# A change to a kernel

A Trainium2 kernel in raw Bass for eight cores. Each change is traced through the code before it is run; then its result is given, and at the end why.

## The inputs

From the reference program:

~~~python
D_MODEL = 1024
BATCH = 1
SEQ = 512
DEPTH = 2
D_MIX = D_MODEL
GLA_HEADS = 4
GLA_DK = 64
GLA_DV = 128
GLA_WIDTH = GLA_HEADS * GLA_DV
GLA_KEY_WIDTH = GLA_HEADS * GLA_DK
GLA_GATE_RANK = 16
GLA_GATE_TEMP = 16.0
GLA_CHUNK = 64
MLA_HEADS = 4
MLA_NOPE = 128
MLA_ROPE = 64
MLA_QK = MLA_NOPE + MLA_ROPE
MLA_DV = 128
MLA_WIDTH = MLA_HEADS * MLA_DV
MLA_Q_RANK = 256
MLA_KV_RANK = 128
ROPE_THETA = 10000.0
Q_BLOCK = 128
EPS = 1e-6
IN_SPLITS = (GLA_KEY_WIDTH, GLA_KEY_WIDTH, GLA_WIDTH, GLA_GATE_RANK, GLA_WIDTH,
             MLA_Q_RANK, MLA_KV_RANK, MLA_ROPE, MLA_WIDTH)
D_IN = sum(IN_SPLITS)
DEPTH_2 = 1
HEAD_DIM = 64
DIL_GROUPS = ((128, 1), (512, 4), (2048, 16))
N_GROUPS = 3
HEADS_PER_GROUP = 4
N_ATTN_HEADS = N_GROUPS * HEADS_PER_GROUP
ATTN_W = N_ATTN_HEADS * HEAD_DIM
ATTN_OUT_W = HEADS_PER_GROUP * HEAD_DIM
BLK = 128
SGU_CHUNK = 128
SGU_GROUPS = 4
SGU_W = 512
SGU_GROUP_W = SGU_W // SGU_GROUPS
N_BRANCH = 2
MEM_LEN = 256
MEM_HEADS = 4
def setup_inputs(seed=0):
    out = dict(first_inputs(seed))
    for name, value in second_inputs(seed + 1).items():
        if name != "x":
            out[name + "_2"] = value
    return out
def setup_inputs(seed=0):
    import zlib
    import numpy as np
    out = dict(_drawn_inputs(seed))
    spreads = {}
    factors = {'b_gla_gate': 8.0,
     'gla_norm_g': 4.099,
     'mla_q_norm_g': 8.0,
     'mla_kv_norm_g': 8.0,
     'q_head_g': 8.0,
     'k_head_g': 8.0,
     'g_mix_2': 6.139,
     'b_gate_2': 3.853,
     'g_sgu_2': 8.0,
     'g_cross_2': 8.0,
     'g_mem_2': 8.0,
     'g_ffn_2': 11.857}
    for name, (base, spread) in spreads.items():
        noise = np.random.default_rng([zlib.crc32(name.encode()), seed]).standard_normal(out[name].shape)
        drawn = base * np.exp(spread * noise) if base else spread * noise
        out[name] = __import__('jax').numpy.asarray(drawn.astype(out[name].dtype))
    for name, factor in factors.items():
        out[name] = (out[name] * factor).astype(out[name].dtype)
    return out
~~~

## The kernel

This version passes the check below. Parts that the changes do not touch are left out, as marked.

~~~python
from contextlib import ExitStack
import numpy as np
import concourse.bass as bass
from concourse import mybir
ALU = mybir.AluOpType
ACT = mybir.ActivationFunctionType
F32 = mybir.dt.float32
F32R = mybir.dt.float32r
I32 = mybir.dt.int32
U32 = mybir.dt.uint32
AX_X = mybir.AxisListType.X
N_CORES = 8
P = 128
S = 512
D = 1024
T = S // P
DK = D // P
KB = 1024
EPS = 1e-6
NEG = -3.0e38
PAD_SCORE = -1.0e30
DEPTH = 2
GH, GDK, GDV, GCH = 4, 64, 128, 64
NCH = S // GCH
MH, NOPE, ROPE, MDV = 4, 128, 64, 128
QK = NOPE + ROPE
QR_RANK, KV_RANK = 256, 128
COL_QK, COL_V, COL_LR, COL_GG, COL_C, COL_MG = 0, 512, 1024, 1040, 1552, 2000
# ... lines 29 to 34 stand in the diff
OWN_ROWS = slice(P - OWN, P)
HALVES = (slice(0, OWN), OWN_ROWS)
DIRECT = ('q2', 'u', 'g', 'bs', 'ba', 'wo2', 'qc', 'oc', 'gu', 'dn')
AW = 768
SGW = 512
# ... lines 40 to 46 stand in the diff
FFW = 256
FFN = FF // FFW
STAGES = 4
HRING = 6
RRING = 3
# ... lines 52 to 57 left out
EARLY_SLOTS = 4
RING_SLOTS = 12
OWN_RING = 4
# ... lines 61 to 63 left out
LOOK = 4
LOOK_DVE = 3
LOOK_DVE_OWN = 4
# ... lines 67 to 91 left out
def weight_units():
    units, blocks = [], {}
    def stream(key, pieces, row0, k_tiles, n, per=2):
        ids = []
        for k0 in range(0, k_tiles, per):
# ... lines 97 to 99 left out
        blocks[key] = ids
# ... lines 101 to 110 left out
        for part_, r in (("wog", 0), ("wom", 512)):
# ... lines 112 to 133 left out
    for part_ in range(1, 3):
# ... lines 135 to 153 left out
        self.known, self.value = known, {}
        self.marks, self.readers, self.bank, self.units = {}, {}, {}, {}
# ... lines 156 to 161 left out
        self.counts, self.sems, self.engine = counts, sems, engine
        self.seen, self.last = {}, (None, 0)
    def wait_ge(self, sem, value):
        if value > self.seen.get(id(sem), 0):
            self.engine.wait_ge(sem, value)
            self.seen[id(sem)] = value
    def mark(self, sem, *key, frees=None, by=1):
        name, value = self.counts.add(sem, (sem,) + key, by)
        self.last = (self.sems[name], value)
        if frees is not None:
            self.counts.readers.setdefault(frees, []).append(self.counts.marks[(sem,) + key])
        return by
    def raises(self, key, frees=None):
        return self.sems[key[0]], self.mark(*key, frees=frees)
def program(nc, ctx, known, a, out):
    c = Counts(known)
    sems = {name: ctx.enter_context(nc.semaphore(name)) for name in SEMAPHORES}
    def done(*key):
        if known is None:
            return None, 0
        name, value = known.marks[key]
        return sems[name], value
    def at(*key):
        return done(*key)[1]
    def sb(name, shape, dt=F32):
        return ctx.enter_context(nc.sbuf_tensor(name, shape, dt))
    ident = sb("ident", [P, P])
# ... lines 189 to 211 left out
    def place(name, shape, at, dt=F32):
# ... lines 213 to 220 left out
    a_hl = place("a_hl", [P, 2, DK, S], A_AT, F32R)
    a_hi, a_lo = a_hl[:, 0], a_hl[:, 1]
    xn = place("xn", [P, T, D], 0)
# ... lines 224 to 304 left out
    SS, RS, RV, RT = 0, 32, 64, 128
    DEN, NMX, RD = 160, 200, 240
    MX2, LSE, AL, SUM2, SLOPE, HEAD_SHIFT = 280, 300, 320, 340, 350, 360
    MEM_SS, MEM_RS, SV_SS, SV_RS, OWN_SS, OWN_RS, OWN_REST = 370, 374, 378, 380, 382, 384, 386
# ... lines 309 to 323 left out
        ps = ps[:, (k % 2) * 2 * P:(k % 2 + 1) * 2 * P]
# ... lines 325 to 348 left out
    units, blocks = weight_units()
    n_units = len(units)
# ... lines 351 to 377 left out
    EARLY = FIRST + 1
    slot_sem.append(IN_FFN)
    slot_sem += [LAST + s for s in range(EARLY_SLOTS)]
    slot_sem[IN_FFN + 1] = TEMP + 1
    IN_RINGS = EARLY + EARLY_SLOTS
# ... lines 383 to 391 left out
    joins = {0: [(s, None, n_units) for s in range(RRING)]
# ... lines 393 to 411 left out
        joins[u_] = [tuple(joining)]
# ... lines 413 to 415 left out
    first_ffn = blocks[("gu", 0)][0][0]
    joins[first_ffn + JOIN_C] = [(s, ("psum_ready", "vc", 2, 1), n_units) for s in
                                 [LAST + half_ + s_ for s_ in range(half_)] + [IN_RINGS + s_ for s_ in range(2 * (HRING - OWN_RING), RING_SLOTS)]]
    for u_, *joining in (
            (first_ffn + JOIN_A, TEMP, ("psum_ready", "bs", 1), n_units),
            (first_ffn + JOIN_A + 1, TEMP + 2, ("psum_ready", "wo2", 1), n_units),
            (first_ffn + JOIN_B, IN_FFN, ("psum_ready", "cs"), n_units),
            (first_ffn + JOIN_B + 1, IN_FFN + 3, ("psum_ready", "cpT"), n_units),
# ... lines 424 to 430 stand in the diff
        slot, event, last_unit = free.pop(0)
        slot_of.append(slot)
        freed_by.append(event)
        free.append((slot, ("w_used" if u in direct else "w_split", u), last_unit))
    def slot_semaphore(n):
        return f"w_raw{n}" if n < FIRST + RING_SLOTS - T else f"load_x{n - (FIRST + RING_SLOTS - T)}"
    def raw_view(u):
        kk, n, _ = units[u]
# ... lines 439 to 447 left out
    for i, (_, name, n) in enumerate(GAINS):
# ... lines 449 to 452 left out
    def gain(name, k):
        return gains[:, row[name] + k:row[name] + k + 1]
    def gains_of(name, n, k=0):
        return gains[:, row[name] + k:row[name] + k + n].unsqueeze(2).to_broadcast([P, n, OWN])
    def own_tiles(ps, n=4):
# ... lines 458 to 464 left out
    def _(engine):
        pe = Engine(c, sems, engine)
        holder, count, done_units, ring = [None] * 8, [0], [0], list(range(8))
        def take(key):
            b = ring[count[0] % len(ring)]
            count[0] += 1
            if holder[b] is not None:
                for reader in (known.readers[holder[b]] if known else []):
                    pe.wait_ge(sems[reader[0]], reader[1])
            holder[b] = key
            c.bank[key] = b
            return psum[:, b, :]
        def skip(n):
            count[0] += n
        def ready(key):
            c.units[key] = done_units[0]
            return pe.mark("psum_ready", *key)
        def transposes(key, pieces, dst_n=P):
            ps = take(key)
            for j, (src, off) in enumerate(pieces):
                n_part, n_free = src.shape[0], src.shape[1]
# ... lines 486 to 492 stand in the diff
            k = 0
            for u, kk in blocks[key]:
                pe.wait_ge(*done("w_split", u))
                wh, wl = (unit_view(r, u, kk, n) for r in (w_hi, w_lo))
                for j in range(kk):
                    if x_key is not None:
                        pe.wait_ge(*done(*x_key, k0 + k))
                    for m in outs:
                        if m not in banks:
                            banks[m] = take(key + (m,))
                        if mode == "tok":
                            xh, xl = sel(hi[:, k0 + k, :], m), sel(lo[:, k0 + k, :], m)
                            pairs = [(xh, wh[:, j, :]), (xh, wl[:, j, :]), (xl, wh[:, j, :])]
                            ps = banks[m][:, 0:n]
                        else:
                            f = slice(m * P, min((m + 1) * P, n))
                            if m in needed:
                                xh, xl = needed_columns(hi[:, k0 + k, :]), needed_columns(lo[:, k0 + k, :])
                            else:
                                xh, xl = hi[:, k0 + k, cols], lo[:, k0 + k, cols]
                            pairs = [(wh[:, j, f], xh), (wh[:, j, f], xl), (wl[:, j, f], xh)]
                            ps = banks[m][0:f.stop - f.start, 0:cols.stop - cols.start]
                            if m in needed:
                                ps = by_six(banks[m][0:f.stop - f.start, :])
                        for i, (lhs, rhs) in enumerate(pairs):
                            ins = nc.tensor.matmul(ps, lhs, rhs, start=(first and k == 0 and i == 0),
                                                   stop=(final and k == total - 1 and i == 2))
                        last = k == total - 1
                        if last and m == outs[-1]:
                            done_units[0] += 1
                        if last:
                            ins.then_inc(sems["psum_ready"], ready(key + (m,)))
                    k += 1
                if k < total:
# ... lines 527 to 534 stand in the diff
                    total = sum(kk for _, kk in blocks[key])
                    k = 0
                    for u, kk in blocks[key]:
                        pe.wait_ge(*done("w_split", u))
                        wh, wl = (unit_view(r, u, kk, 512) for r in (w_hi, w_lo))
                        for j in range(kk):
                            if x_key is not None:
                                pe.wait_ge(*done(*x_key, k0 + k))
                            xh, xl = (x_tile(s_[:, k0 + k, :], t) for s_ in (hi, lo))
                            nc.tensor.matmul(ps, xh, wh[:, j, :], start=(k == 0), stop=False)
# ... lines 545 to 571 stand in the diff
                for k in range(DK):
                    by_vector = l == 0 and t < T - 1
                    if (t == T - 1 or by_vector) and k == 0:
                        pe.wait_ge(sems["xn"], at("xn", nm, t))
                    if k == (0 if t < T - 1 else DK // 2) and not by_vector:
                        pe.wait_ge(sems["xn_act"], at("xn_act", nm, t))
                    if len(banks) <= k // 2:
# ... lines 579 to 581 left out
                    if t % 2 == 1 and k % 2 == 1:
                        ins.then_inc(sems["psum_ready"], ready(("hT", nm, half_, k // 2)))
        def product_by_halves(key, l, n, hi, lo, sel, turned_behind):
            for half_ in range(2):
                banks, k = {}, 0
                for i, (u, kk) in enumerate(blocks[key]):
                    pe.wait_ge(*done("w_split", u))
                    wh, wl = (unit_view(r, u, kk, n) for r in (w_hi, w_lo))
                    for j in range(kk):
                        pe.wait_ge(*done("x_split", ("norm", l), half_, k))
                        for m in (2 * half_, 2 * half_ + 1):
# ... lines 593 to 599 left out
                            if k == DK - 1:
                                if m == T - 1:
                                    done_units[0] += 1
                                ins.then_inc(sems["psum_ready"], ready(key + (m,)))
# ... lines 604 to 611 left out
        pe.wait_ge(sems["const"], at("const", "ident"))
        pe.wait_ge(sems["load_gains"], at("load_gains"))
        transposes(("gains",), [(g_rows[0:NROW, :], 0)])
        for l in range(DEPTH):
            nm = ("norm", l)
            t0 = FIRST_TILE[l]
            if l == 0:
                half_transposes(l, 0)
            sel, needed = (token_tile, ()) if l == 0 else (mixed_tile, range(4))
# ... lines 621 to 630 left out
                ins.then_inc(sems["psum_ready"], ready(("logit", l, m)))
# ... lines 632 to 650 left out
                                ins.then_inc(sems["psum_ready"], ready(("gs", l, tp, par)))
# ... lines 652 to 664 left out
                    ins.then_inc(sems["psum_ready"], ready(("gu", l, tp, cc)))
# ... lines 666 to 679 left out
                                    ins.then_inc(sems["psum_ready"], ready(("go", l, tp, par)))
# ... lines 681 to 695 left out
                                        ins.then_inc(sems["psum_ready"], ready(("go", l, tp, par)))
# ... lines 697 to 740 left out
            def mla_scores(h):
                pe.wait_ge(sems["qkT"], at("qkT", l, "qr", h // 2))
                r = HALVES[h % 2]
                for tiles in (range(t0, 2), range(2, T)) if h == 0 else (range(t0, T),):
# ... lines 745 to 747 left out
                    for i, ps, n, tok in sums:
                        ins = nc.tensor.matmul(ps[:, 0:n], q_rt[r, h // 2, tok], k_rt[r, h // 2, 0:n],
                                               start=False, stop=True)
                        ins.then_inc(sems["psum_ready"], ready(("s", l, h, i)))
            def mla_turn(h):
                for i in range(t0, T):
                    pe.wait_ge(*done("probs", l, h, i))
# ... lines 755 to 757 left out
            def mla_out(h):
# ... lines 759 to 763 left out
                for j in range(T):
                    pe.wait_ge(*done("probs_t", l, h, j))
# ... lines 766 to 768 left out
                ins.then_inc(sems["psum_ready"], ready(("pv", l, h)))
            mla_scores(0)
            for h in range(MH):
                if h + 1 < MH:
                    mla_scores(h + 1)
                else:
                    between(T - 1, 6, 1)
                mla_turn(h)
# ... lines 777 to 788 stand in the diff
            total = sum(kk for _, kk in blocks[key])
            k = 0
            for u, kk in blocks[key]:
                pe.wait_ge(*done("w_raw", u))
                raw = raw_view(u).rearrange("p (k n) -> p k n", k=kk)
                for j in range(kk):
                    pe.wait_ge(*done(*wait(k)))
# ... lines 796 to 802 left out
            ins.then_inc(sems["psum_ready"], ready(key))
            c.marks[("w_used", u)] = c.marks[("psum_ready",) + key]
        def turn(key, parts, by=fold):
            ps = take(("T",) + key)
            m = 0
            for part_, n in parts:
                pe.wait_ge(*done("staged", *part_))
# ... lines 810 to 813 left out
            ins.then_inc(sems["psum_ready"], ready(("T",) + key))
        def own_transposes(nm, b):
            ps = take(("hT", nm, b))
            pe.wait_ge(sems["own_x"], at("own_x", nm, b))
            for k in range(DK // 2):
                at_ = (b * DK // 2 + k) * P
                ins = nc.tensor.transpose(ps[:, k * OWN:(k + 1) * OWN], x[OWN_ROWS, T - 1, at_:at_ + P],
                                          ident[OWN_ROWS, OWN_ROWS])
            ins.then_inc(sems["psum_ready"], ready(("hT", nm, b)))
        def own_mix(k):
# ... lines 824 to 834 stand in the diff
        for g in (1, 2, 0):
            ps = take(("ds", g))
            for pr in range(2):
                pe.wait_ge(sems["k2_copied"], at("k2_copied", 2 * g + pr))
                for hh in range(2):
                    r = slice(64 * hh, 64 * hh + 64)
                    ins = nc.tensor.matmul(ps[r, pr * KEYS:(pr + 1) * KEYS], q2[r, 2 * g + pr, :],
                                           k2[r, 2 * g + pr, :], start=True, stop=True)
            ins.then_inc(sems["psum_ready"], ready(("ds", g)))
        product(("v2n",), "tok", range(1, 3), 256, a_hi, a_lo)
        own_product(("u",), own_mix, mix_ready)
        pe.wait_ge(sems["mix_split"], at("mix_split", "run"))
# ... lines 847 to 849 left out
        ps = take(("wsT",))
        for g in range(4):
            ins = nc.tensor.transpose(ps[:, g * OWN:(g + 1) * OWN], ws[:, g, :], ident[0:OWN, 0:OWN])
        ins.then_inc(sems["psum_ready"], ready(("wsT",)))
        for b in range(4):
# ... lines 855 to 857 left out
            if b == 1:
# ... lines 859 to 864 left out
                ins.then_inc(sems["psum_ready"], ready(("mix",)))
# ... lines 866 to 875 left out
        ps = take(("dv",))
# ... lines 877 to 879 left out
        for g in range(3):
            pe.wait_ge(*done("pt2", g))
# ... lines 882 to 891 left out
        ins.then_inc(sems["psum_ready"], ready(("dv",)))
# ... lines 893 to 913 left out
        ps = take(("cs",))
# ... lines 915 to 918 left out
        ins.then_inc(sems["psum_ready"], ready(("cs",)))
# ... lines 920 to 926 left out
        ps = take(("cpv",))
# ... lines 928 to 933 left out
        ins.then_inc(sems["psum_ready"], ready(("cpv",)))
# ... lines 935 to 963 left out
    def _(engine):
        act = Engine(c, sems, engine)
        rounded, look_ahead = [0], [LOOK]
        def round_until(n):
            while rounded[0] < min(n, n_units):
                u = rounded[0]
                rounded[0] += 1
                if u in direct:
                    continue
                kk, n_, _ = units[u]
                act.wait_ge(*done("w_raw", u))
                if ring_before(u) is not None:
                    act.wait_ge(*done("w_used", ring_before(u)))
                nc.scalar.activation(w_hi[:, ring_row(u), 0:kk * n_], raw_view(u),
                    ACT.Copy).then_inc(sems["w_hi"], act.mark("w_hi", u))
        def bank_of(*key, look=None):
            if known is not None:
                round_until(known.units[key] + (look or look_ahead[0]))
# ... lines 982 to 988 stand in the diff
            nc.scalar.activation(xn[:, t, first:D], x[:, t, first:D], ACT.Copy,
                scale=st[:, RS + t:RS + t + 1]).then_inc(sems["xn_act"], act.mark("xn_act", nm, t))
        def square_half(nm, t):
            act.wait_ge(*done("x_half", nm))
            nc.scalar.activation(xn[:, t, 0:D // 2], x[:, t, 0:D // 2], ACT.Square,
                accum_out=st[:, HALF:HALF + 1]).then_inc(sems["half_squares"], act.mark("half_squares", nm))
        def square_tile(nm, t, begin=0):
            act.wait_ge(*done("x", nm, t))
# ... lines 997 to 1004 stand in the diff
                if t == tiles[0]:
# ... lines 1006 to 1011 stand in the diff
                ps = bank_of("hT", nm, half_, k // 2, look=look)
                if l > 0 and half_ == 0 and k >= GH:
# ... lines 1014 to 1024 stand in the diff
            n_q = (T - t0) * P
            first_units = [u for u, _ in blocks[("c", l)]]
            if l == 0:
                square_tile(nm, 0)
                square_tile(nm, 1)
                round_until(first_units[0] + 1)
                square_tile(nm, 2)
# ... lines 1032 to 1049 left out
            for t in range(T):
                ps = bank_of("c", l, t)
                if t == 0 and l > 0:
                    act.wait_ge(sems["y_split"], at("y_split", 0, 7))
                nc.scalar.activation(cbuf[:, t, :], ps[:, 0:C_W + RANK], ACT.Copy).then_inc(sems["c_copied"],
                    act.mark("c_copied", l, t, frees=("c", l, t)))
            for t in range(T):
                ps = bank_of("v", l, t)
                nc.scalar.activation(v_g[:, t, :], ps, ACT.Copy).then_inc(sems["v_copied"], act.mark("v_copied", l,
# ... lines 1059 to 1064 left out
            nc.scalar.activation(lr_t[:, :], ps[0:RANK, :], ACT.Copy).then_inc(sems["lr_copied"],
                act.mark("lr_copied", l, frees=("lrT", l)))
            for m in range(4):
                ps = bank_of("qk", l, m)
                if l == 0 or m >= 2:
                    nc.scalar.activation(whole(qk_t[:, m, :], l), whole(ps, l, True), ACT.Copy).then_inc(sems["qk_copied"],
                        act.mark("qk_copied", l, m, frees=("qk", l, m)))
                else:
                    for dst, src in needed_pieces(qk_t[:, m, :], ps):
                        nc.scalar.activation(dst, src, ACT.Copy).then_inc(sems["qk_copied"], act.mark("qk_copied", l,
# ... lines 1075 to 1099 left out
                    act.wait_ge(sems["psum_ready"], at("psum_ready", "s", l - 1, MH - 1, T - 1))
# ... lines 1101 to 1167 left out
            turned = ([("kn", h, k_nt) for h in range(MH)] + [("kr", m, k_rt) for m in range(2)]
                      + [("qn", 0, q_nt), ("qn", 1, q_nt), ("qr", 0, q_rt), ("qn", 2, q_nt), ("qn", 3, q_nt),
                         ("qr", 1, q_rt)])
            for what, h, dst in turned:
# ... lines 1172 to 1174 left out
                scale = gain((what[0] + "_head_g", l), 0) if what[1] == "n" else 1.0
                n_tok = S if what[0] == "k" else n_q
                nc.scalar.activation(dst[:, h, 0:n_tok], ps[:, 0:n_tok], ACT.Copy, scale=scale).then_inc(sems["qkT"],
# ... lines 1178 to 1188 left out
            def turn(h, j):
                ps = bank_of("pT", l, h, j)
                seen = slice((max(j, t0) - t0) * P, n_q)
                nc.scalar.activation(probs_t[:, j, seen], ps[:, seen],
                    ACT.Copy).then_inc(sems["probs_t"], act.mark("probs_t", l, h, j, frees=("pT", l, h, j)))
            def normalise_last(h):
                col = RD + h * T + T - 1
                act.wait_ge(sems["one_over"], at("one_over", l, h, T - 1))
                nc.scalar.activation(probs[:, h % 2, T - 1, :], probs[:, h % 2, T - 1, :], ACT.Copy,
                    scale=st[:, col:col + 1]).then_inc(sems["probs_act"], act.mark("probs_act", l, h, T - 1))
# ... lines 1199 to 1201 left out
            for h in range(MH):
# ... lines 1203 to 1211 left out
                nc.scalar.activation(a_hi[:, GH + h, :], ytmp[:, h % 2, :], ACT.Copy).then_inc(sems["y_hi"],
# ... lines 1213 to 1215 left out
        def round_past(key, look):
            if known is not None:
                round_until(known.units[key] + look)
        def own_squares(nm, look):
            round_past(*look)
            act.wait_ge(sems["own_x"], at("own_x", nm, 1))
            nc.scalar.activation(own_sq[OWN_ROWS, :], x[OWN_ROWS, T - 1, :], ACT.Square,
                accum_out=st[OWN_ROWS, OWN_SS:OWN_SS + 1]).then_inc(sems["own_squares"], act.mark("own_squares", nm))
        def own_norm(nm, look):
# ... lines 1225 to 1232 stand in the diff
        for m in range(4):
            ps = bank_of("k2p", m)
            nc.scalar.activation(k2[:, 2 + m, :], ps[:, 0:KEYS], ACT.Copy).then_inc(sems["k2_copied"],
                act.mark("k2_copied", 2 + m, frees=("k2p", m)))
        for m in range(2):
            ps = bank_of("k2n", m)
            nc.scalar.activation(k2[:, m, :], ps[:, 0:KEYS], ACT.Copy).then_inc(sems["k2_copied"],
                act.mark("k2_copied", m, frees=("k2n", m)))
        ps = bank_of("T", "q2")
        nc.scalar.activation(q2[:, :, :], own_tiles(ps, 6), ACT.Copy, scale=0.125).then_inc(sems["q2_copied"],
            act.mark("q2_copied", frees=("T", "q2")))
        for t in range(2):
            ps = bank_of("v2p", t)
            nc.scalar.activation(v2[:, t, 256:AW], ps, ACT.Copy).then_inc(sems["v2_copied"],
# ... lines 1247 to 1263 left out
        for t in (1, 2):
            ps = bank_of("v2n", t)
            nc.scalar.activation(v2[:, t - 1, 0:256], ps[:, 0:256], ACT.Copy).then_inc(sems["v2_copied"],
                act.mark("v2_copied", "n", t, frees=("v2n", t)))
        ps = bank_of("sv", 0)
        nc.scalar.activation(sv[:, :], ps, ACT.Gelu_apprx_tanh).then_inc(sems["sv_gelu"],
            act.mark("sv_gelu", frees=("sv", 0)))
        ps = bank_of("T", "u")
        nc.scalar.activation(u_t[:, :, :], own_tiles(ps), ACT.Gelu_apprx_tanh).then_inc(sems["u_gelu"],
            act.mark("u_gelu", frees=("T", "u")))
        ps = bank_of("wsT")
        nc.scalar.activation(w_st[:, :, :], own_tiles(ps), ACT.Copy).then_inc(sems["wst_copied"],
# ... lines 1276 to 1289 left out
        for kp in range(4):
            ps = bank_of("mT", kp)
            for k in (2 * kp, 2 * kp + 1):
                nc.scalar.activation(m_hl[:, 0, k, :], ps[:, k % 2 * 256:k % 2 * 256 + 256], ACT.Copy,
                    scale=gain("mem", k)).then_inc(sems["m_hi"], act.mark("m_hi", k))
        ps = bank_of("dv")
# ... lines 1296 to 1304 left out
        ps = bank_of("T", "qc")
        nc.scalar.activation(qc_t[:, :, :], own_tiles(ps), ACT.Copy).then_inc(sems["qc_copied"],
            act.mark("qc_copied", frees=("T", "qc")))
        ps = bank_of("cs")
# ... lines 1309 to 1318 left out
        ps = bank_of("cpT")
        nc.scalar.activation(pct[:, :, :].rearrange("p m i -> p (m i)"), ps, ACT.Copy).then_inc(sems["pct"],
            act.mark("pct", frees=("cpT",)))
        ps = bank_of("cpv")
        nc.scalar.activation(yc[:, :, :], own_tiles(ps), ACT.Copy).then_inc(sems["yc"], act.mark("yc", frees=("cpv",)))
        own_norm("ffn", (("oc", 1), HRING))
        def put_on_stage(i, look):
            ps = bank_of("gu", i, look=look)
            before = staged[staged.index(("gu", i)) - STAGES]
            act.wait_ge(sems["psum_ready"], at("psum_ready", "T", *before))
# ... lines 1329 to 1332 left out
        for i in range(FFN):
            look = 2 if i >= FFN - 2 else HRING - 1
# ... lines 1335 to 1350 left out
        nc.scalar.activation(xn[OWN_ROWS, T - 1, 0:D // 2], xn[OWN_ROWS, T - 1, 0:D // 2], ACT.Copy,
            scale=st[OWN_ROWS, OWN_RS:OWN_RS + 1]).then_inc(sems["result_act"], act.mark("result_act"))
    @block.vector
    def _(engine):
# ... lines 1355 to 1358 left out
        def split_low(u):
            kk, n_, _ = units[u]
# ... lines 1361 to 1366 left out
        def lo_until(n):
            while split[0] < min(n, n_units):
                if on_dve[split[0]] and split[0] not in direct:
                    split_low(split[0])
                split[0] += 1
        def lo_past(key, look=None):
            if known is not None:
                lo_until(known.units[key] + (look or look_ahead[0]))
        def bank_of(*key, look=None):
            lo_past(key, look)
            dve.wait_ge(sems["psum_ready"], at("psum_ready", *key))
            return bank(key)
        def rsqrt(n, scale, sig, first=0, ss=SS, to=RS, rest=-0.5 * EPS, part_=slice(0, P)):
# ... lines 1380 to 1406 left out
        def split_lo(sig, lo, src, hi, frees=None, scalar=None):
            if scalar is None:
                v.tensor_tensor(lo, src, hi.bitcast(F32), ALU.subtract).then_inc(*dve.raises(sig, frees=frees))
            else:
                v.scalar_tensor_tensor(out=lo, in0=src, scalar=scalar, in1=hi.bitcast(F32), op0=ALU.mult,
                    op1=ALU.subtract).then_inc(*dve.raises(sig, frees=frees))
        def norm_tile(nm, t):
            rest = -0.5 * EPS
            if t == T - 1 and nm != norms[0]:
                rest = st[:, HALF + 1:HALF + 2]
                dve.wait_ge(sems["half_squares"], at("half_squares", nm))
                v.tensor_scalar(rest, st[:, HALF:HALF + 1], -0.5 / D, -0.5 * EPS, ALU.mult,
                    ALU.add).then_inc(sems["dve_step"], dve.mark("dve_step"))
            dve.wait_ge(sems["x_squares"], at("x_squares", nm, t))
            rsqrt(1, 1.0 / D, ("x_rs", nm, t), first=t, rest=rest)
            if t == T - 1:
                dve.wait_ge(*dve.last)
                v.tensor_scalar(xn[:, t, 0:D // 2], x[:, t, 0:D // 2], st[:, RS + t:RS + t + 1], None,
                    ALU.mult).then_inc(sems["xn"], dve.mark("xn", nm, t))
        def first_tile(nm, t):
            norm_tile(nm, t)
            if t < T - 1:
                dve.wait_ge(*dve.last)
                v.tensor_scalar(xn[:, t, :], x[:, t, :], st[:, RS + t:RS + t + 1], None,
                    ALU.mult).then_inc(sems["xn"], dve.mark("xn", nm, t))
        def split_half(l, half_, ks, look=None):
            nm = ("norm", l)
            for k in ks:
                ps = bank_of("hT", nm, half_, k // 2, look=-1)
                dve.wait_ge(sems["x_hi"], at("x_hi", nm, half_, k | 1))
# ... lines 1437 to 1448 stand in the diff
                v.tensor_tensor(x[:, t, b * 512:(b + 1) * 512], x[:, t, b * 512:(b + 1) * 512], ps,
                    ALU.add).then_inc(sems["dve_step"], dve.mark("dve_step", frees=key + (b, t)))
        def residual_tile(key, halves, nm, t, first=0):
            if t == first:
                dve.wait_ge(*dve.last)
            for b in halves:
                ps = bank_of(*key, b, t, look=2)
                name = ("x", nm, t) if b == 1 else ("x_half", nm) if t == T - 1 else STEP
                v.tensor_tensor(x[:, t, b * 512:(b + 1) * 512], x[:, t, b * 512:(b + 1) * 512], ps,
                    ALU.add).then_inc(*dve.raises(name, frees=key + (b, t)))
# ... lines 1459 to 1534 left out
        for l in range(DEPTH):
            nm = ("norm", l)
            t0 = FIRST_TILE[l]
# ... lines 1538 to 1551 left out
                    residual_tile(("wom", l - 1), (0, 1), nm, t)
                    norm_tile(nm, t)
                residual_tile(("wom", l - 1), (0,), nm, T - 1)
                split_half(l, 0, range(GH))
                residual_tile(("wom", l - 1), (1,), nm, T - 1)
# ... lines 1557 to 1569 left out
            dve.wait_ge(sems["psum_ready"], at("psum_ready", "hT", nm, 1, DK // 2 - 1))
# ... lines 1571 to 1669 left out
                        dve.wait_ge(sems["psum_ready"], at("psum_ready", "go", l, tp - 1, par))
# ... lines 1671 to 1756 left out
            def maxima(h):
                for i in range(t0, T):
# ... lines 1759 to 1763 left out
                    v.tensor_tensor_reduce(out=ps[:, 0:n], in0=ps[:, 0:n], in1=unseen(l, i),
                        scale=-QK ** (-0.5), scalar=-NEG, op0=ALU.add, op1=ALU.min,
# ... lines 1766 to 1782 left out
            for h in range(MH):
# ... lines 1784 to 1808 left out
                dve.wait_ge(sems["y_hi"], at("y_hi", l, GH + h))
# ... lines 1810 to 1826 left out
        def own_split(nm, b):
# ... lines 1828 to 1830 left out
            v.tensor_tensor(own_g[:, own, :], own_tiles(ps, DK // 2), gains_of(nm, DK // 2, b * DK // 2),
                ALU.mult).then_inc(sems["own_gained"], dve.mark("own_gained", nm, b, frees=("hT", nm, b)))
# ... lines 1833 to 1844 left out
        def put_on_stage(key, n=512, look=None):
            ps = bank_of(*key, look=look)
            before = staged.index(key) - STAGES
            if before >= 0:
                last_turn = ("T", "q2") if staged[before][0] == "q2" else ("T",) + staged[before]
# ... lines 1850 to 1863 stand in the diff
        look_ahead[0] = LOOK_DVE_OWN
        put_on_stage(("q2", 0), 384)
        put_on_stage(("q2", 1), 384)
        dve.wait_ge(sems["load_mem"], at("load_memory"))
# ... lines 1868 to 1879 left out
        for g in (1, 2, 0):
            ps = bank_of("ds", g)
            for pr in range(2):
                tile = 2 * g + pr
                dve.wait_ge(*dve.last)
                v.scalar_tensor_tensor(out=p2[:, tile, :], in0=dist[:, g, :], scalar=st[:, SLOPE + tile:SLOPE + tile + 1],
                    in1=ps[:, pr * KEYS:(pr + 1) * KEYS], op0=ALU.mult, op1=ALU.add).then_inc(sems["attn_bias"],
# ... lines 1887 to 1931 left out
        ps = bank_of("mix")
# ... lines 1933 to 1943 left out
        ps = bank_of("dp", 2)
# ... lines 1945 to 1976 left out
        ps = bank_of("cs")
# ... lines 1978 to 1990 left out
        for i in range(FFN):
            if i + 1 < FFN:
                lo_past(("gu", i + 1), 2 if i + 2 == FFN else None)
            look = (2 if i == FFN - 2 else 1) if i >= FFN - 2 else LOOK_DVE_OWN
# ... lines 1995 to 1997 left out
                dve.wait_ge(sems["psum_ready"], at("psum_ready", "dn", i - 3, 1))
# ... lines 1999 to 2016 left out
    def _(engine):
# ... lines 2018 to 2029 left out
        def lo_until(n):
            while split[0] < min(n, n_units):
                u = split[0]
                split[0] += 1
                if on_dve[u]:
                    continue
                kk, n_, _ = units[u]
                pool.wait_ge(sems["w_hi"], at("w_hi", u))
                if ring_before(u) is not None:
                    pool.wait_ge(*done("w_used", ring_before(u)))
                g.tensor_tensor(w_lo[:, ring_row(u), 0:kk * n_], raw_view(u), w_hi[:, ring_row(u),
                    0:kk * n_].bitcast(F32), ALU.subtract).then_inc(sems["w_split"], pool.mark("w_split", u))
# ... lines 2042 to 2067 left out
        for group, cols, first in ((0, slice(0, P), -P), (0, slice(P, 2 * P), -P - 1),
                                   (1, slice(0, P), -3 * P), (1, slice(P, 2 * P), -P),
                                   (2, slice(0, P), -3 * P), (2, slice(P, 2 * P), -P)):
            part_ = dist[:, group, cols]
            pool.wait_ge(*pool.last)
            g.iota(part_.bitcast(I32), [[2, cols.stop - cols.start]], base=first, channel_multiplier=-2).then_inc(
                sems["pool_step"], pool.mark("pool_step"))
            pool.wait_ge(*pool.last)
            g.tensor_copy(part_, part_.bitcast(I32)).then_inc(sems["pool_step"], pool.mark("pool_step"))
# ... lines 2077 to 2081 left out
    def _(engine):
# ... lines 2083 to 2088 left out
        def load_units(n):
            while loaded[0] < min(n, n_units):
                u = loaded[0]
                kk, n_, _ = units[u]
                if freed_by[u] is not None:
                    sp.wait_ge(*done(*freed_by[u]))
# ... lines 2095 to 2115 left out
        put("load_small", ws[:, :, :], a["w_sgu_own"].rearrange("g t s -> t g s"))
        load_units(2 * RRING + EARLY_SLOTS)
        sp.wait_ge(*done("w_split", RRING + EARLY_SLOTS - 1))
        put("load_place_sg_b", pad_keys[:, :, :].rearrange("p w k -> p (w k)"), spread(a["pad"][S:S + 2 * KEYS], P), key=("pad_read",))
        def load_past(*key, look=LOOK):
# ... lines 2121 to 2127 stand in the diff
        put("load_mem", g_fin[:, :], spread(a["g_final_2"], P), key=("load_g_fin",))
        load_units(n_units)
        for b, ready in enumerate(("result_act", "result")):
            half_ = slice(b * D // 2, (b + 1) * D // 2)
            sp.wait_ge(sems[ready], at(ready))
            put("stored", out[:, half_], xn[OWN_ROWS, T - 1, half_])
# ... lines 2134 to 2136 left out
def packed_weights(inputs):
    units, _ = weight_units()
    out = np.zeros((len(units), P, UNIT), np.float32)
    for u, (kk, n, pieces) in enumerate(units):
        at = 0
# ... lines 2142 to 2147 left out
def core_inputs(core, x_all, positions, w_sgu, b_sgu):
# ... lines 2149 to 2154 left out
    tiles = np.concatenate([first[0::2], first[1::2], second[0::2], second[1::2]])
# ... lines 2156 to 2176 left out
    for core in range(N_CORES):
# ... lines 2178 to 2182 left out
    for _ in range(2):
# ... lines 2184 to 2192 left out
    for core in range(N_CORES):
# ... lines 2194 to 2196 left out
~~~

## The check

Each version is built for the chip and then run in the instruction-level simulator with its race detector on. The run must end, and the outputs must be finite and agree with the reference within bounds. A version can fail by a data race, a semaphore race, a deadlock, NaN or inf, wrong values, a read of memory that it has not written, or a refusal by the build. The simulator fills memory that was never written with NaN and refuses most reads of bytes that still belong to an earlier tile. The race detector takes semaphore waits and drains, with what follows from them, as order. Queue order serves between TensorE's matmuls and transposes, except in the row-tile case below; on another engine it does not order a compute instruction's write after an earlier compute instruction's read, whatever the distance. It also counts as data races, when nothing orders them, two engines on one PSUM bank and 32-partition quadrant, reads included; two matmuls from different row tiles of one tiling mode into one bank and quadrant; and two Pool instructions in which different Q7 cores both read or both write the same 16 partitions, the cores being counted from each operand's start partition. A wait on an engine's compute instruction covers its earlier compute instructions. Most reads of SBUF or PSUM bytes last written under another tensor's name are refused, padding included.

## Change 1, to the kernel above

~~~diff
--- before.py
+++ after.py
@@ -29,6 +29,7 @@
 C_W = QR_RANK + KV_RANK + ROPE
 RANK = 16
 FIRST_TILE = (0, 1)
+OUT_ORDER = ((0, 1, 2, 3), (1, 3, 2))
 BETWEEN = ({0: 0, 1: 1, 2: 2}, {0: 1, 2: 2})
 AT = T + 3
 OWN = 64
@@ -40,7 +41,6 @@
 COL2_U, COL2_SV, COL2_G = 3 * AW, 3 * AW + SGW, 3 * AW + 2 * SGW
 KEYS = 2 * P
 KEPT = 3 * P
-MIX_COLUMNS = [(1, slice(0, P)), (2, slice(2 * P, 3 * P)), (3, slice(P, 2 * P))]
 MEM = 256
 CH = 4
 FF = 2816
@@ -424,7 +424,7 @@
             (first_ffn + JOIN_B + 2, IN_FFN + 1, ("psum_ready", "cpv"), n_units)):
         joins[u_] = joins.get(u_, []) + [tuple(joining)]
     u_ = first_own + JOIN_R
-    joins[u_] = joins.get(u_, []) + [(IN_RINGS + s_, ("psum_ready", "wom", 1, 1, T - 1), n_units) for s_ in range(2 * (HRING - OWN_RING))]
+    joins[u_] = joins.get(u_, []) + [(IN_RINGS + s_, ("psum_ready", "wom", 1, 1, OUT_ORDER[1][-1]), n_units) for s_ in range(2 * (HRING - OWN_RING))]
     slot_of, freed_by, free = [], [], []
     for u in range(n_units):
         free = [entry for entry in joins.get(u, []) + free if entry[2] >= u]
@@ -486,7 +486,7 @@
                 ins = nc.tensor.transpose(ps[0:n_free, off:off + n_part], src, ident[0:n_part, 0:n_part])
             ins.then_inc(sems["psum_ready"], ready(key))
         def product(key, mode, outs, n, hi, lo, x_key=None, sel=token_tile, cols=slice(0, S), k0=0,
-                    banks=None, final=True, needed=()):
+                    banks=None, final=True, needed=(), behind=None):
             first = banks is None
             banks = banks or {}
             total = sum(kk for _, kk in blocks[key])
@@ -527,8 +527,10 @@
                     done_units[0] += 1
                     ins.then_inc(sems["w_used"], pe.mark("w_used"))
                 c.marks[("w_used", u)] = c.marks[("w_used",) if k < total else ("psum_ready",) + key + (outs[-1],)]
+                if behind is not None and k == behind[0]:
+                    behind[1]()
             return banks
-        def product_by_token(keys, tiles, hi, lo, x_key=None, k0=0):
+        def product_by_token(keys, tiles, hi, lo, x_key=None, k0=0, last=T - 1):
             for t in tiles:
                 for key in keys:
                     ps = take(key + (t,))
@@ -545,27 +547,28 @@
                             nc.tensor.matmul(ps, xh, wl[:, j, :], start=False, stop=False)
                             ins = nc.tensor.matmul(ps, xl, wh[:, j, :], start=False, stop=(k == total - 1))
                             k += 1
-                        if t == T - 1:
+                        if t == last:
                             done_units[0] += 1
                             if k < total:
                                 ins.then_inc(sems["w_used"], pe.mark("w_used"))
                                 c.marks[("w_used", u)] = c.marks[("w_used",)]
                     ins.then_inc(sems["psum_ready"], ready(key + (t,)))
-                    if t == T - 1:
+                    if t == last:
                         c.marks[("w_used", u)] = c.marks[("psum_ready",) + key + (t,)]
-        def norm_transposes(nm, tiles):
-            banks = []
-            for t, cols in tiles:
-                for k in range(DK):
-                    if t == T - 1 and k == 0:
-                        pe.wait_ge(sems["xn"], at("xn", nm, t))
-                    if k == (0 if t < T - 1 else DK // 2):
-                        pe.wait_ge(sems["xn_act"], at("xn_act", nm, t))
-                    if len(banks) < DK:
-                        banks.append(take(("hT", nm, k)))
-                    ins = nc.tensor.transpose(banks[k][:, cols], xn[:, t, k * P:(k + 1) * P], ident[:, :])
-                    if t == T - 1:
-                        ins.then_inc(sems["psum_ready"], ready(("hT", nm, k)))
+        def mix_transposes(part_, t):
+            per = 2 if part_ == "a" else 4
+            for k in range(DK):
+                if t == T - 1 and k == 0:
+                    pe.wait_ge(sems["xn"], at("xn", "mix", t))
+                if k == (0 if t < T - 1 else DK // 2):
+                    pe.wait_ge(sems["xn_act"], at("xn_act", "mix", t))
+                if len(turned[part_]) <= k // per:
+                    turned[part_].append(take(("hT", "mix", part_, k // per)))
+                at_ = (k % per) * (KEPT - P if part_ == "a" else P) + (P if t == T - 1 else 0)
+                ins = nc.tensor.transpose(turned[part_][k // per][:, at_:at_ + P], xn[:, t, k * P:(k + 1) * P], ident[:, :])
+                if t > 1 and k % per == per - 1:
+                    ins.then_inc(sems["psum_ready"], ready(("hT", "mix", part_, k // per)))
+        turned = {"a": [], "b": []}
         def half_transposes(l, half_):
             nm, banks = ("norm", l), []
             for t in (2 * half_, 2 * half_ + 1):
@@ -777,12 +780,14 @@
                 if h in BETWEEN[l]:
                     between(BETWEEN[l][h], 5, 2)
                 mla_out(h)
-            out_of = [("wom", l, 0), ("wom", l, 1)]
-            product_by_token(out_of, range(t0, T - 1), a_hi, a_lo, x_key=("y_split", l), k0=GH)
-            product_by_token(out_of[0:1], [T - 1], a_hi, a_lo, k0=GH)
+            out_of, *early, last = [("wom", l, 0), ("wom", l, 1)], *OUT_ORDER[l]
+            product_by_token(out_of, early, a_hi, a_lo, x_key=("y_split", l), k0=GH, last=last)
+            if l + 1 == DEPTH:
+                mix_transposes("a", 1)
+            product_by_token(out_of[0:1], [last], a_hi, a_lo, k0=GH, last=last)
             if l + 1 < DEPTH:
                 half_transposes(l + 1, 0)
-            product_by_token(out_of[1:2], [T - 1], a_hi, a_lo, k0=GH)
+            product_by_token(out_of[1:2], [last], a_hi, a_lo, k0=GH, last=last)
         def own_product(key, lhs, wait, n=512, ps=None, first=True, final=True):
             if ps is None:
                 ps = take(key)
@@ -824,11 +829,12 @@
             return mix_own[:, k, :]
         def mix_ready(k):
             return ("mix_split",)
-        norm_transposes("mix", MIX_COLUMNS)
-        product(("k2p",), "feat", range(4), 512, a_hi, a_lo, x_key=("x_split", "mix"), cols=slice(0, KEYS))
+        mix_transposes("a", 3)
+        product(("k2p",), "feat", range(4), 512, a_hi, a_lo, x_key=("x_split", "mix", "a"), cols=slice(0, KEYS),
+                behind=(3 * DK // 4, lambda: mix_transposes("b", 2)))
         for b in range(2):
             own_product(("q2", b), own_mix, mix_ready, n=384)
-        product(("k2n",), "feat", range(2), 256, a_hi, a_lo, cols=slice(P, KEPT))
+        product(("k2n",), "feat", range(2), 256, a_hi, a_lo, x_key=("x_split", "mix", "b"), cols=slice(P, KEPT))
         turn(("q2",), [(("q2", 0), 384), (("q2", 1), 384)])
         product(("v2p",), "tok", range(2), 512, a_hi, a_lo)
         pe.wait_ge(sems["q2_copied"], at("q2_copied"))
@@ -982,7 +988,6 @@
             act.wait_ge(sems["psum_ready"], at("psum_ready", *key))
             return bank(key)
         xn_shared = (("norm", 1), "mix")
-        before = {("norm", 1): ("wom", 0, 1, 3), "mix": ("wom", 1, 1, 3)}
         def scale_tile(nm, t):
             first = 0 if t < T - 1 else D // 2
             act.wait_ge(sems["x_rs"], at("x_rs", nm, t))
@@ -997,8 +1002,7 @@
             nc.scalar.activation(xn[:, t, begin:D], x[:, t, begin:D], ACT.Square,
                 accum_out=st[:, SS + t:SS + t + 1]).then_inc(sems["x_squares"], act.mark("x_squares", nm, t))
         def norm_squares(nm, tiles):
-            if known is not None:
-                round_until(known.units[before[nm]] + HRING - 4)
+            round_until(first_units[1] + 1)
             for t in tiles:
                 if t == T - 1:
                     square_half(nm, t)
@@ -1006,6 +1010,13 @@
                     act.wait_ge(*done("xn_free", nm))
                 square_tile(nm, t, D // 2 if t == T - 1 else 0)
                 scale_tile(nm, t)
+        def round_mix(part_):
+            per, cols = (2, slice(0, KEYS)) if part_ == "a" else (4, slice(KEYS, KEPT))
+            n_tok = cols.stop - cols.start
+            for k in range(DK):
+                ps = bank_of("hT", "mix", part_, k // per, look=-1)
+                nc.scalar.activation(a_hi[:, k, cols], ps[:, k % per * n_tok:(k % per + 1) * n_tok], ACT.Copy,
+                    scale=gain("mix", k)).then_inc(sems["x_hi"], act.mark("x_hi", "mix", part_, k))
         def round_half(l, half_, ks, look=-1):
             nm = ("norm", l)
             for k in ks:
@@ -1014,11 +1025,6 @@
                     act.wait_ge(sems["psum_ready"], at("psum_ready", "wom", l - 1, 1, T - 1))
                 nc.scalar.activation(half_columns(a_hi[:, k, :], l, half_), half_of_bank(ps, k, l), ACT.Copy,
                     scale=gain(nm, k)).then_inc(sems["x_hi"], act.mark("x_hi", nm, half_, k))
-        def norm_round(nm, gname, n_tok=S):
-            for k in range(DK):
-                ps = bank_of("hT", nm, k, look=HRING - 4 + (k >= 4) + (k >= 6))
-                nc.scalar.activation(a_hi[:, k, 0:n_tok], ps[:, 0:n_tok], ACT.Copy, scale=gain(gname, k)).then_inc(sems["x_hi"],
-                    act.mark("x_hi", nm, k))
         for l in range(DEPTH):
             nm = ("norm", l)
             t0 = FIRST_TILE[l]
@@ -1225,8 +1231,19 @@
             round_past(*look)
             own_squares(nm, look)
         look_ahead[0] = HRING
-        norm_squares("mix", range(1, T))
-        norm_round("mix", "mix", KEPT)
+        mix_units = [u for u, _ in blocks[("k2p",)]]
+        round_until(mix_units[1] + 1)
+        act.wait_ge(*done("xn_free", "mix"))
+        square_tile("mix", 1)
+        scale_tile("mix", 1)
+        square_half("mix", 3)
+        square_tile("mix", 3, D // 2)
+        scale_tile("mix", 3)
+        round_until(mix_units[3] + 1)
+        round_mix("a")
+        square_tile("mix", 2)
+        scale_tile("mix", 2)
+        round_mix("b")
         act.wait_ge(*act.last)
         nc.scalar.activation(run_hl[:, 0].rearrange("p k (q i) -> p k q i", q=2), run_columns(a_hi),
             ACT.Copy).then_inc(sems["mix_hi"], act.mark("mix_hi", "run"))
@@ -1437,12 +1454,15 @@
                 split_lo(("x_split", nm, half_, k), half_columns(a_lo[:, k, :], l, half_), half_of_bank(ps, k, l),
                          half_columns(a_hi[:, k, :], l, half_), frees=("hT", nm, half_, k // 2) if k % 2 == 1 else None,
                          scalar=gain(nm, k))
-        def norm_split(nm, gname, n_tok=S):
+        def split_mix(part_):
+            per, cols = (2, slice(0, KEYS)) if part_ == "a" else (4, slice(KEYS, KEPT))
+            n_tok = cols.stop - cols.start
             for k in range(DK):
-                ps = bank_of("hT", nm, k, look=2 + k // 2)
-                dve.wait_ge(sems["x_hi"], at("x_hi", nm, k))
-                split_lo(("x_split", nm, k), a_lo[:, k, 0:n_tok], ps[:, 0:n_tok], a_hi[:, k, 0:n_tok],
-                         frees=("hT", nm, k), scalar=gain(gname, k))
+                ps = bank_of("hT", "mix", part_, k // per, look=-1)
+                dve.wait_ge(sems["x_hi"], at("x_hi", "mix", part_, k - k % per + per - 1))
+                split_lo(("x_split", "mix", part_, k), a_lo[:, k, cols], ps[:, k % per * n_tok:(k % per + 1) * n_tok],
+                         a_hi[:, k, cols], frees=("hT", "mix", part_, k // per) if k % per == per - 1 else None,
+                         scalar=gain("mix", k))
         def residual(key, b, tiles):
             for t in tiles:
                 ps = bank_of(*key, b, t, look=2)
@@ -1850,14 +1870,21 @@
                 dve.wait_ge(sems["psum_ready"], at("psum_ready", *last_turn))
             v.tensor_copy(stage_of(key)[:, 0:n], ps[:, 0:n]).then_inc(sems["staged"],
                 dve.mark("staged", *key, frees=key))
-        for t in range(1, T):
+        for t in OUT_ORDER[1][:-1]:
             residual_tile(("wom", DEPTH - 1), (0, 1), "mix", t, first=1)
             norm_tile("mix", t)
-        norm_split("mix", "mix", KEPT)
+        lo_until(blocks[("k2p",)][1][0] + 1)
+        residual_tile(("wom", DEPTH - 1), (0,), "mix", 2)
+        lo_until(blocks[("k2p",)][3][0] + 1)
+        residual_tile(("wom", DEPTH - 1), (1,), "mix", 2)
+        split_mix("a")
+        norm_tile("mix", 2)
         dve.wait_ge(*dve.last)
         own_columns = slice(2 * P - OWN, 2 * P)
         v.tensor_tensor(mix_own[:, :, :], a_hi[:, :, own_columns].bitcast(F32), a_lo[:, :, own_columns].bitcast(F32),
             ALU.add).then_inc(sems["mix_split"], dve.mark("mix_split"))
+        split_mix("b")
+        dve.wait_ge(*dve.last)
         dve.wait_ge(sems["mix_hi"], at("mix_hi", "run"))
         v.tensor_copy(run_hl[:, 1].rearrange("p k (q i) -> p k q i", q=2), run_columns(a_lo)).then_inc(
             sems["mix_split"], dve.mark("mix_split", "run"))
@@ -2121,7 +2148,7 @@
             if known is not None:
                 load_units(known.units[key] + look)
             sp.wait_ge(sems["psum_ready"], at("psum_ready", *key))
-        load_past("hT", "mix", DK - 1, look=20)
+        load_past("hT", "mix", "b", 1, look=20)
         put("load_place_sg_b", sg_b[:, :, :].rearrange("p g t -> p (g t)"), spread(a["b_sgu_own"].rearrange("g t -> (g t)"), P))
         put("load_mem", mem[:, :, :], a["mem_2"][0].rearrange("(t p) d -> p t d", p=P), key=("load_memory",))
         load_past("hT", "ffn", 1, look=EARLY - HRING)
~~~

### Trace

**1. The hunks in order.**
- `OUT_ORDER` gives layer 1's wom tile order as 1, 3, 2.
- `MIX_COLUMNS` goes.
- The join at `first_own + JOIN_R` now follows the last tile in `OUT_ORDER[1]`.
- `product` gains `behind`, and `product_by_token` gains `last`.
- `norm_transposes` becomes `mix_transposes`: part "a" (tiles 1 and 3, four banks) and part "b" (tile 2, two banks).
- The wom tail puts `mix_transposes("a", 1)` before the last tile. `k2p` runs part "b" after k reaches 6, and `k2n` waits on part "b".
- ACT: `before` goes, `norm_squares` rounds to `first_units[1] + 1`, `round_mix` is new, and the mix sequence is written out.
- DVE: `split_mix` is new, the order of residuals and norms changes, and `mix_own` is written between the parts.
- SP: the load gate becomes `("hT", "mix", "b", 1)`.

**2. Unpacking and unit accounting.** `out_of, *early, last = [...], *OUT_ORDER[l]` gives early [0, 1, 2], last 3 for layer 0, and early [1, 3], last 2 for layer 1. Does wom release its units too early? With `last=2`, `if t == last:` is false for tiles 1 and 3, so `w_used` and `done_units` move only in tile 2's calls. Other callers keep the default 3. The join names ("wom", 1, 1, 2), which is the final product. This closes.

**3. Columns.** Part "a", k=0: tile 1 at 0:128, tile 3 at 128:256. For k=1: 256:384 and 384:512. Part "b": k%4*128, so 0:128 up to 384:512. Both parts fill one 512-float bank. The destinations are `a_hi[:, k, 0:256]` and `a_hi[:, k, 256:384]`, so tiles 1, 3, 2 land where `MIX_COLUMNS` put them. `t > 1 and k % per == per - 1` raises "a" keys 0 to 3 only with tile 3, and "b" keys 0 and 1 with tile 2.

**4. Banks.** Number the takes from the layer 1 wom as 0, assuming the eight-bank `ring` printed.
- Tile 1 takes 0, 1; tile 3 takes 2, 3; "a" takes 4 to 7; tile 2 takes 0, 1.
- `k2p` takes 2, 3, 4, 5; "b" takes 6, 7; `q2` takes 0, 1.

Tile 2 waits for tile 1's residuals. `k2p` m=2 waits for x_split "a" 1 and m=3 for "a" 3. "b" waits for "a" 5 and "a" 7. DVE can finish all of part "a" without `k2p`, so no cycle arises. The `frees` key is `("hT", "mix", part_, k // per)`, the same tuple as in `take`.

Can ACT and DVE meet on a bank? The Trainium skill's PSUM page says two engines on one bank and quadrant collide, even when both read. `split_mix` waits for x_hi at `k - k % per + per - 1`, ACT's last read of that bank. PE refills only after the DVE reader, which follows ACT. This closes.

**5. Transposes between matmuls.** `behind` runs at k == 6, after the third two-tile unit, while `k2p`'s groups are open in banks 2 to 5. The transposes go to 6 and 7. The PSUM page confines clearing of written bits to the bank written, so the sums stand. In part "a", clearing leaves data alone, so tile 1's columns survive tile 3's transposes. `c.marks[("w_used", u)]` is set before `behind[1]()`, so it keeps its own semaphore mark.

**6. Deadlock through xn.** PE stops in `mix_transposes("a", 1)` for xn_act 1 before wom tile 2. ACT must first pass `round_until(mix_units[1] + 1)`. Do those units need a ring row that wom still holds? `ring_before` is left out. Four wom units X-4 to X-1 and six rows give X the row of X-6 and X+1 that of X-5, both before wom. The removed lookahead, units of wom plus `HRING - 4` = 2, names the same two units. X+2 and X+3 would take wom half 0's rows. ACT rounds those after `scale_tile("mix", 3)`. DVE splits them after the half-0 residual of tile 2 and before half 1. Half 0 is finished by PE without either. On the printed constants this closes.

**7. The engine chain.** DVE: residual 1, norm 1, residual 3, norm 3. ACT: square 1, scale 1, half-square 3, square 3, scale 3. Norm 3 needs both squares of tile 3, and both need only DVE's earlier residuals. PE then does wom tile 2 and "a" 3, after `xn` 3 and `xn_act` 3. ACT does `round_mix("a")`, DVE `split_mix("a")`. ACT squares 2 after x 2; DVE's `norm_tile("mix", 2)` waits for it, ACT scales, PE transposes "b" on `xn_act` 2, and ACT and DVE finish "b". No arrow goes backwards.

**8. Memory hazards.** `round_mix("a")` overwrites columns that held wom's input. Its psum_ready wait is on transposes issued after every wom product, so those reads are covered. Part "b" writes 256:384 while `k2p` reads 0:256, so they are disjoint. Squaring and scaling `xn[:, 2, :]` write the same bytes; scaling waits for `x_rs`, which follows `x_squares`. The split residual of tile 2 raises the step mark for half 0 and ("x", "mix", 2) for half 1, and a wait on half 1 covers half 0. The rsqrt scratch is reused at tile 2 only after ACT's square, which waited on a DVE mark later than norm 3.

**9. mix_own and run.** `own_columns` is 192:256, wholly in part "a". `dve.wait_ge(*dve.last)` after norm 2 covers the a_lo writes, and `split_mix("a")` had waited for x_hi. Could `mix_own` lie over `xn`, still needed for tile 2? Its placement is left out; no printed line shows an overlap. The added `dve.wait_ge(*dve.last)` after `split_mix("b")` orders the copy of `run_columns(a_lo)`. ACT's `act.wait_ge(*act.last)` covers `run_columns(a_hi)`.

**10. Later consumers.** `k2n` reads 128:384 and waits for x_split "b" k, raised on DVE after all of "a". `v2p` reads 0:256 and `v2n` reads 128:384, both after it. `q2` waits for `mix_split`. Operands are the kinds used before: fp32 PSUM reads by ACT and DVE with one tensor input from PSUM, and SBUF writes.

**11. Lookahead and SP.** `look=-1` is truthy, so "a" asks for X-1 and "b" for X+2, both already processed. `first_units[1]` is layer 1's second "c" unit, which matches wom's count plus 2 if "c" comes next. In the unknown pass `done` returns value 0, so the unguarded `round_until` adds no wait. SP's key is raised in `ready`, at a count three units higher, X+3. SP therefore loads up to X+23 before that gate. The loads held behind it, `sg_b` and `mem` among them, serve stages after `k2p`.

**12. Weighing.** No fault follows from the printed lines. The riskiest new access is PE's early transpose of tile 1, inserted ahead of the product that frees later ring rows. It closes because ACT's first `round_until` stops at `mix_units[1] + 1`. The remaining doubt is in the omitted ring mapping, the `xn_free` mark and the placement of `mix_own`. The forecast is a pass.

Verdict before the run: it passes the check (chance of passing: 79 in 100).

### Result

The version passed the check. It also gave the right result on a Trainium2 chip.

## Why change 1 passed

A near version failed with a data race:

~~~text
RaceCondition: Single-core race (core 0)
READ(a_hl) without proper synchronization with prior op WRITE(a_hl) which is DVE instruction #670, but this READ is only synchronized with DVE instructions through #668.
[cut]
~~~

From that version to this one:

~~~diff
--- before.py
+++ after.py
@@ -1885,4 +1885,5 @@
             ALU.add).then_inc(sems["mix_split"], dve.mark("mix_split"))
         split_mix("b")
+        dve.wait_ge(*dve.last)
         dve.wait_ge(sems["mix_hi"], at("mix_hi", "run"))
         v.tensor_copy(run_hl[:, 1].rearrange("p k (q i) -> p k q i", q=2), run_columns(a_lo)).then_inc(
~~~

The easiest break is on VectorE's own queue. `split_mix("b")` writes `a_lo[:, k, 256:384]`, and the next compute instruction, `v.tensor_copy(run_hl[:, 1]..., run_columns(a_lo))`, reads `a_lo`, a view of `a_hl`.

In the old code a single `dve.wait_ge(*dve.last)` stood after the whole `norm_split`, ahead of both `mix_own` and the run copy, so it covered every `a_lo` write. The change leaves that wait before `mix_own`, where it covers only part "a", and puts new writes after it. The second `dve.wait_ge(*dve.last)` covers them, because each split's `dve.raises` moves `last` forward to the final part "b" mark.

The near version differs only by that line. Its message names a read of `a_hl` not ordered after DVE #670, with order reaching only #668. The message does not name the reader, but the added line stands directly before the run copy. The gap fits the first part "b" split as #670: the wait before `mix_own` reaches norm 2's last step, and `mix_own` lies between the two. The intervening `mix_hi` wait is on ACT's copy of `run_columns(a_hi)`, which waits for no part "b" split, so it does not supply the missing order.

The check's rule orders by waits and drains. The VectorE page also says that the pipeline flush does not make a same-engine read after write safe. The near version on a chip: not run.

The trace in hindsight. The forecast was right. Step 9 decided it: it tied the second `dve.wait_ge(*dve.last)` to `run_columns(a_lo)`, the exact line the near version lacks. Step 12 ranked the early transpose of tile 1 as the riskiest access; the near run shows the run copy is a tested one.



Recounted: `k2p` in banks 2 to 5, part "b" in 6 and 7, `behind` at k == 6, own columns 192:256, and an SP load bound of X+23 all agree with the code.

Steps 4 and 6 rested on the left-out bank ring changes and `ring_before`; step 9 rested on the placement of `mix_own`, and step 12 also left `xn_free` open. The pass settles these for the simulator, and the right chip result is one run beside it.

To carry over. When a VectorE pass that writes a buffer is split in two and its closing wait stays between the parts, check that a VectorE wait covering the last write, or an explicit drain, stands ahead of every later VectorE read of the second part's bytes.
